# A change to a kernel

A Trainium2 kernel in raw Bass. Each change is traced through the code before it is run; then its result is given, and at the end why.

## The inputs

From the reference program:

~~~python
D_MODEL = 2048
BATCH = 1
SEQ = 256
DEPTH = 1
HEAD_DIM = 128
BRANCH_W = D_MODEL // 2
N_BRANCH = 3
NSA_HEADS = BRANCH_W // HEAD_DIM
NSA_KV_HEADS = NSA_HEADS // 4
NSA_GROUP = NSA_HEADS // NSA_KV_HEADS
CMP_BLOCK = 32
CMP_STRIDE = 16
SEL_BLOCK = 64
SEL_TOPK = 16
WINDOW = 512
Q_BLOCK = 128
SEL_QCHUNK = 16
SB_HEADS = BRANCH_W // HEAD_DIM
HG_DK = 128
HG_DV = 128
HG_HEADS = BRANCH_W // HG_DV
HG_CHUNK = 64
D_FF = 256 * ((8 * D_MODEL // 3 + 255) // 256)
CONV_W = 3
REL_BUCKETS = 32
REL_MAX_DIST = 128
EPS = 1e-6
NEG = -1e30
TINY = 1e-30
NSA_Q = NSA_HEADS * HEAD_DIM
NSA_KV = NSA_KV_HEADS * HEAD_DIM
NSA_GATE = 3 * NSA_HEADS
SB_W = SB_HEADS * HEAD_DIM
HG_KW = HG_HEADS * HG_DK
HG_VW = HG_HEADS * HG_DV
SPLIT_SIZES = (NSA_Q,) + (NSA_KV,) * 6 + (NSA_GATE,) + (SB_W,) * 3 + (HG_KW, HG_KW, HG_VW, HG_VW, N_BRANCH * D_MODEL)
IN_COLS = sum(SPLIT_SIZES)
N_HEADS = 4
BRANCH_WIDTH = N_HEADS * HEAD_DIM
N_BRANCHES = 4
DIFF_DIM = HEAD_DIM // 2
IDX_HEADS = 16
def setup_inputs(seed=0):
    out = dict(first_inputs(seed))
    for name, value in second_inputs(seed + 1).items():
        if name != "x":
            out[name + "_2"] = value
    return out
def setup_inputs(seed=0):
    import zlib
    import numpy as np
    out = dict(_drawn_inputs(seed))
    spreads = {}
    factors = {'norm_attn': 3.96,
     'nsa_q_gain': 8.0,
     'nsa_k_gain': 8.0,
     'cmp_pos': 8.0,
     'rel_bias': 7.347,
     'hg_norm_gain': 8.0,
     'norm_ffn': 4.158,
     'conv_b': 4.206,
     'diff_lq1_2': 64.0,
     'diff_lk1_2': 6.183,
     'diff_lq2_2': 42.048,
     'diff_lk2_2': 31.096,
     'diff_subln_w_2': 42.788,
     'norm_w_2': 3.713,
     'fox_b_f_2': 8.0}
    for name, (base, spread) in spreads.items():
        noise = np.random.default_rng([zlib.crc32(name.encode()), seed]).standard_normal(out[name].shape)
        drawn = base * np.exp(spread * noise) if base else spread * noise
        out[name] = jnp.asarray(drawn.astype(out[name].dtype))
    for name, factor in factors.items():
        out[name] = (out[name] * factor).astype(out[name].dtype)
    return out
~~~

## The kernel

This version passes the check below. Parts that the changes do not touch are left out, as marked.

~~~python
from contextlib import ExitStack
import math
import concourse.bass as bass
import numpy as np
from concourse import mybir
F32 = mybir.dt.float32
F32R = mybir.dt.float32r
I32 = mybir.dt.int32
ALU = mybir.AluOpType
ACT = mybir.ActivationFunctionType
AX = mybir.AxisListType.X
T = 256
P = 128
D = 2048
KT = D // P
# ... lines 16 to 30 left out
SEG = 384
# ... lines 32 to 105 left out
C_EPS = 0
C_ID = C_EPS + 1
C_NEG1, C_LE, C_SBM = (C_ID + i * P for i in range(1, 4))
C_HGM = C_SBM + SEG
C_GT = C_HGM + 7 * P
C_ROW = C_GT + P
N_CONST = C_ROW + 1
# ... lines 113 to 125 left out
def build(nc, wstream, xT_d, const_d, vec_d, tab_d, hot_d, out):
    bias_d = nc.dram_tensor("bias_scratch", (N_BROW, P, PITCH), F32, kind="Internal").ap()
    row_d = nc.dram_tensor("row_scratch", (N_BROW, SEG), F32, kind="Internal").ap()
    x1_d = nc.dram_tensor("x1_scratch", (P, KT, T), F32, kind="Internal").ap()
    x2_d = nc.dram_tensor("x2_scratch", (P, KT, T), F32, kind="Internal").ap()
    gate_d = nc.dram_tensor("gate_scratch", (6, 4, 2, P, 512), F32, kind="Internal").ap()
    with ExitStack() as ctx:
        base = (nc.sbuf_base + 63) // 64 * 64
        TILE = T * 4
# ... lines 135 to 140 left out
        top = [o_small]
        def at(name, shape, offset, dt=F32):
            return nc.alloc_sbuf_tensor_at(name, shape, dt, offset=offset)
        def small(name, cols, dt=F32):
            t = at(name, [P, cols], top[0], dt)
            top[0] += (cols * 4 + 31) // 32 * 32
# ... lines 147 to 154 left out
        SCR = at("scratch", [P, KT * T], o_ar + 76 * TILE)
        XT = at("XT", [P, KT, T], o_ar + 76 * TILE)
        GL = at("GL", [P, KT * T], o_hl)
        XV = [[at(f"XV{i}{j}", [P, 8, P], o_ar + a * TILE, F32R) for j, a in enumerate(two)] for i, two in enumerate(((8, 72), (12, 16)))]
# ... lines 159 to 164 left out
        SCRR = at("scratch_r", [P, KT * T], o_ar + 76 * TILE, F32R)
# ... lines 166 to 177 left out
        XG = [XT, A[:, 72:88, :], GL[:, :].rearrange("p (k t) -> p k t", t=T), XT2]
        U_STEP = (16, 32, 36)
        UX = [at(f"UX{i}", [P, KT + d, T], o_ar + a * TILE, F32R) for i, (a, d) in enumerate(zip((40, 24, 8), U_STEP))]
        UH = [u[:, 0:KT, :] for u in UX]
        UL = [u[:, d:d + KT, :] for u, d in zip(UX, U_STEP)]
# ... lines 183 to 189 stand in the diff
        tab = small("tab", N_BROW)
        btile = [small(f"btile{i}", SEG) for i in range(2)]
        rstd = small("rstd", T)
        o_gates = top[0]
# ... lines 194 to 197 left out
        sc = small("sc", 32)
        st = small("st", 32)
# ... lines 200 to 205 left out
        top8 = small("top8", 16)
        lam = small("lam", 16)
        gring = [[SCR[:, 3072 + t * 512:3584 + t * 512] for t in range(2)], [A[:, 56:58, :].rearrange("p a t -> p (a t)"), at("gates_vc", [P, 2 * T], o_gates)[:, :]]]
        assert top[0] <= nc.sbuf_usable_end, (top[0], nc.sbuf_usable_end)
# ... lines 210 to 216 stand in the diff
        def token_half(h):
            return slice(h * P, h * P + P)
        sums = [M[:, b, 0:T] for b in (5, 5, 0, 5)]
        def early_bank(r, j):
# ... lines 221 to 241 left out
        def gate_blocks(g):
            k = (g - B_G) // 4
            first = B_G + 16 * (k // 4) + 8 * (k % 4 // 2) + k % 2
            return slice(first, first + 8, 2) if B_G <= g < B_Y else slice(g, g + 4)
# ... lines 246 to 269 left out
 att_s att_logit att_max att_exp att_p att_pt att_ptc att_o att_out
 head_sq sum_hi head_ss head_ln head_rstd""".split()
# ... lines 272 to 280 left out
        class Step:
            def __init__(self, eng, sem):
                self.eng, self.sem, self.n, self.it, self.per = eng, sem, 0, 0, 0
            def mark(self, ins):
                ins.then_inc(self.sem, 1)
                self.n += 1
                return ins
            def hold(self):
                self.eng.wait_ge(self.sem, self.n + self.it * self.per)
            def link(self, ins):
                self.mark(ins)
                self.hold()
# ... lines 293 to 311 left out
        def fourth(k):
            return slice(k * 512, k * 512 + 512)
# ... lines 314 to 336 left out
        LAST = slice(KT - 4, KT)
# ... lines 338 to 368 left out
            o = (V_ATTN, V_FFN, V_N2, V_FIN)[r]
            return vec[:, o + c:o + c + 1] if isinstance(c, int) else vec[:, bass.ds(c + o, 1)]
        def sb_buf(h):
            o = (h % 2) * 4 * SEG
            return [SCR[:, o + i * SEG:o + (i + 1) * SEG] for i in range(4)]
# ... lines 374 to 379 stand in the diff
        @block.sync
        def _(sp):
            def load(n, slot):
                g = group_of(n) if isinstance(n, int) else None
                if g is None:
# ... lines 385 to 393 left out
            def reload(n, slot, turn, i, j):
# ... lines 395 to 425 left out
            sp.dma_start(cst[:, C_ID:], const_d[:, C_ID:]).then_inc(s["const_in"], 16)
# ... lines 427 to 450 left out
            for h in range(2):
                for k, (a, b) in enumerate(zip(OUT_AT, OUT_AT[1:])):
# ... lines 453 to 457 left out
        def _(pool):
# ... lines 459 to 482 left out
            def quarter(k):
                return slice(4 * k, 4 * k + 4)
# ... lines 485 to 514 left out
            for half, done in enumerate((8, 16)):
                pool.wait_ge(s["xd_done"], done)
                h = slice(8 * half, 8 * half + 8)
# ... lines 518 to 543 left out
        def _(pe):
            def mm3(ps, w, mh, ml, slot, first, last, **kw):
                pe.matmul(ps, whi[slot][:, w], mh, start=first, stop=False, **kw)
                pe.matmul(ps, whi[slot][:, w], ml, start=False, stop=False, **kw)
                return pe.matmul(ps, wlo[slot][:, w], mh, start=False, stop=last, **kw)
# ... lines 549 to 558 left out
            def cols(t):
                return slice(t * P, (t + 1) * P)
# ... lines 561 to 575 left out
            def project(n0, count, mh, ml, fresh=None):
                u0 = use(n0)
                def body(n, slot, turn, i, j):
# ... lines 579 to 618 left out
            def unit_block(ps, n, k0, total, xh, xl):
# ... lines 620 to 622 left out
                for t in range(2):
                    bank = ps[t].rearrange("p (c f) -> p c f", c=4)
# ... lines 625 to 630 left out
            def merged_turn(sem, done, free, mg, u, banks):
# ... lines 632 to 634 left out
                for t in range(2):
                    for c in range(4):
                        o, to = u * 1024 + t * 512 + c * P, (c % 2) * T + t * P
                        ins = turn(banks[c // 2][:, to:to + P], mg[:, o:o + P])
# ... lines 639 to 655 left out
            def pair(n0, sem, marks, mh, mx, between=None, after=None):
                u0 = use(n0)
                pe.wait_ge(s["evac_done"], u0 - 1)
                for part, (count, ks) in enumerate(marks):
                    pe.wait_ge(sem, count)
                    for b in range(2):
                        if part == 0:
# ... lines 663 to 665 left out
                        if part == len(marks) - 1:
# ... lines 667 to 669 left out
                        if after and after[0] == (part, b):
# ... lines 671 to 688 left out
            def norm_sums(r):
                bank = sums[r]
                if r != 0:
                    pe.wait_ge(s["acc_ready"], r)
                    ins = pe.matmul(bank, ones, sqsum[:, :], start=True, stop=r != 2)
                if r in (0, 2):
                    pe.wait_ge(s["ones_in"], 1)
                    pe.wait_ge(s["sq_sum"], 5 if r == 0 else 8)
                    ins = pe.matmul(bank, ones, SQ[r][:, 0, :], start=r == 0, stop=True)
# ... lines 698 to 708 left out
                    ins = group(early_bank(r, j), range(KT), KT, cols, lambda k: UH[r][:, k, :], lambda k: ux(r, k), n % RING)
                    ins.then_inc(s["gemm_done"], 1)
            def sum_parts(bank, hi, lo):
                pe.matmul(bank, ones_r[:, :], hi, start=True, stop=False)
# ... lines 713 to 718 stand in the diff
            def piece(n, q):
                pe.wait_ge(*piece_done("lo", n, q))
                if n:
                    ins = group(early_bank(0, n), range(4 * q, 4 * q + 4), KT, cols, lambda k: UH[0][:, k, :], lambda k: ux(0, k), n)
# ... lines 723 to 732 left out
            for h in range(2):
                pe.wait_ge(*half_done("lo", h))
# ... lines 735 to 754 left out
            for b in range(6):
                c = slice(b * 512, (b + 1) * 512)
                ins = sum_parts(M[:, b, :], nsa_hi[:, c], SCRR[:, c])
# ... lines 758 to 780 left out
            for j in range(2):
                ins = turn(M[:, 5, j * 30:j * 30 + 30], SCR[0:30, 768 + j * P:768 + (j + 1) * P], 30)
# ... lines 783 to 792 left out
            advance(1)
            pe.wait_ge(s["head_sq"], 2)
            pe.matmul(M[:, 0, 0:30], ones, gl[:, 0:30], start=True, stop=True).then_inc(s["head_ss"], 1)
            advance(1)
            pe.wait_ge(s["cmp_ready"], 1)
# ... lines 798 to 804 stand in the diff
                pe.matmul(M[:, 0, 0:T + 16], q1, KB[:, g, :], start=True, stop=True)
                pe.matmul(M[:, 0, T + 16:SEG + 32], q0, KB[:, g, 0:P + 16], start=True, stop=True)
                pe.matmul(M[:, 1, 0:T], q1, A[:, 16 + g, :], start=True, stop=True)
                pe.matmul(M[:, 1, T:SEG], q0, A[:, 16 + g, 0:P], start=True, stop=True).then_inc(s["att_s"], 1)
            nsa_scores(0)
            for h in range(HEADS):
                g = h // 4
# ... lines 812 to 821 stand in the diff
                    nsa_scores(h + 1)
                advance(1)
                pe.wait_ge(s["att_ptc"], h + 1)
                if h:
                    pe.wait_ge(s["att_out"], h)
# ... lines 827 to 841 left out
            for h in range(HEADS):
# ... lines 843 to 847 left out
                for part in sb_parts(h):
                    pe.matmul(M[:, b, 0:SEG], negge[:, :], part, start=False, stop=False, skip_group_check=True)
                pe.matmul(M[:, b, P:T], C(C_NEG1), lm[:, T:SEG], start=False, stop=True,
# ... lines 851 to 862 left out
            for lv in range(8):
                if lv == 0:
# ... lines 865 to 868 left out
                    for b in range(4):
                        c = slice(b * 512, (b + 1) * 512)
                        ins = sum_parts(M[:, 2 + b, :], diag_hi[:, c], SCRR[:, c])
# ... lines 872 to 877 left out
                for h in range(HEADS):
                    w = slice(h * P, h * P + P)
# ... lines 880 to 887 left out
            for h in range(HEADS):
                o, w = M[:, h // 2, (h % 2) * T:(h % 2) * T + T], slice(h * P, h * P + P)
# ... lines 890 to 895 left out
            for b in range(4):
                c = slice(b * 512, (b + 1) * 512)
# ... lines 898 to 969 left out
            for t in range(2):
                ins = turn(M[:, 4, t * 32:t * 32 + 20], A[64:84, 56, t * P:t * P + P], 20, 64)
# ... lines 972 to 974 left out
            pe.matmul(M[:, 5, 0:2], ones, lam[:, 0:2], start=True, stop=True).then_inc(s["fox_mm"], 1)
# ... lines 976 to 978 left out
            le = C(C_LE)
            ls = lsf[:, 24:32]
            pe.matmul(M[:, 4, 0:4], le, ls[:, 0:4], start=True, stop=True)
            pe.matmul(M[:, 4, 4:8], ones, ls[:, 0:4], start=True, stop=False)
# ... lines 983 to 986 left out
            for h in range(HEADS2):
# ... lines 988 to 990 left out
                pe.matmul(o[:, P:T], l0, ones, start=True, stop=False)
# ... lines 992 to 995 left out
            for h in range(IDX_HEADS):
                r = slice(64 * (h % 2), 64 * (h % 2) + 64)
# ... lines 998 to 1006 left out
            def scores(i):
                kind, h = i // HEADS2, i % HEADS2
                b0 = (0, 36, 24, 12)[kind]
                for c in range(2 if kind == 2 else 1):
                    r = slice(64 * c, 64 * c + 64) if kind == 2 else slice(0, P)
# ... lines 1012 to 1015 left out
            scores(0)
            advance(TOPK_STEPS)
            for i in range(4 * HEADS2):
                kind, h = i // HEADS2, i % HEADS2
# ... lines 1020 to 1029 stand in the diff
                if i == 3 * HEADS2:
                    pe.wait_ge(s["head_sq"], 4)
                    for b in range(2):
                        c = slice(b * 512, (b + 1) * 512)
                        ins = sum_parts(M[:, 4 + b, :], diff_hi[:, c], SCRR[:, c])
# ... lines 1035 to 1070 left out
            def turn_last(t):
                pe.wait_ge(s["fin_copy"], t + 1)
                for c in range(4):
                    ins = turn(gps[t][:, c * P:c * P + P], last_tok[t][:, c * P:c * P + P])
# ... lines 1075 to 1083 left out
            for c in range(4):
                pe.matmul(M[:, 1, c * P:c * P + P], XT2[:, KT - 4 + c, token_half(1)], ident, start=c == 0, stop=False, is_transpose=True)
# ... lines 1086 to 1091 left out
            pe.matmul(M[:, 2, 0:P], ones, sqt[:, token_half(0)], start=True, stop=True).then_inc(s["ss_ready"], 1)
# ... lines 1093 to 1097 left out
            pe.matmul(M[:, 5, 0:1], sqsum[:, token_half(1)], ones[:, 0:1], start=True, stop=True).then_inc(s["ss_ready"], 1)
            pe.wait_ge(s["rstd_ready"], 5)
            pe.matmul(M[:, 3, 0:P], rstd[:, P:P + 1].to_broadcast([P, P]), ident, start=True, stop=True).then_inc(s["fin_row"], 1)
            turn_last(1)
        @block.scalar
        def _(act):
            me = Step(act, s["act_step"])
            f = act.activation
            def split(n, slot, turn):
                if isinstance(n, int) and group_of(n) == B_V0:
                    act.wait_ge(v0_sem(slot), 32)
                act.wait_ge(raw_in[slot], (turn + 1) * 16)
                f(whi[slot][:, :], raw[slot][:, :], ACT.Copy).then_inc(s["hi_ready"], 1)
            def ahead(n, slot, turn):
# ... lines 1112 to 1114 left out
                if isinstance(n, int) and n + AHEAD == N_BLOCKS - 1:
                    hi, full = whi[s2 % RING], raw[s2 % RING]
                    act.wait_ge(half_in, 48)
                    f(last_half(hi[:, :], 0), last_half(full[:, :], 0), ACT.Copy).then_inc(s["hi_piece"], 1)
                    act.wait_ge(raw_in[s2 % RING], (turn + s2 // RING + 1) * 16)
                    f(last_half(hi[:, :], 1), last_half(full[:, :], 1), ACT.Copy).then_inc(s["hi_ready"], 1)
                    return
                split(n + AHEAD, s2 % RING, turn + s2 // RING)
            def plain(n0, count, take=None):
                def body(n, slot, turn, i, j):
                    ahead(n, slot, turn)
                    if take:
                        take(n, (use(n0) + j) % 2, i, j, turn - (n0 + j) // RING)
# ... lines 1128 to 1150 left out
            def high(r, k):
                act.wait_ge(s["hp_ready"], 4 * r + k + 1)
                c = slice(4 * k, 4 * k + 4)
# ... lines 1154 to 1171 left out
            def high_piece(n, q):
                act.wait_ge(piece_sem(n, q), 16)
                f(whi[n][:, fourth(q)], raw[n][:, fourth(q)], ACT.Copy).then_inc(piece_done("hi", n, q)[0], 1)
# ... lines 1175 to 1191 left out
            for h in range(2):
                act.wait_ge(raw_in[3] if h else half_in, 16)
                c = slice(1024 * h, 1024 * h + 1024)
                f(whi[3][:, c], raw[3][:, c], ACT.Copy).then_inc(half_done("hi", h)[0], 1)
# ... lines 1196 to 1246 left out
            SE = SCR[:, 0:768]
# ... lines 1248 to 1251 left out
            def nsa_exps(h):
                act.wait_ge(s["att_max"], h + 1)
                seg = [SE[:, 0:T], SE[:, SEG:SEG + T], SE[:, T:SEG], SE[:, SEG + T:768], sc[:, 0:15], sc[:, 16:23]]
# ... lines 1255 to 1258 left out
            for h in range(HEADS):
                advance(2)
                act.wait_ge(s["att_pt"], h + 1)
# ... lines 1262 to 1402 left out
            def hi(pair, b):
# ... lines 1404 to 1474 left out
            for i in range(4 * HEADS2):
                b0 = (0, 36, 24, 12)[i // HEADS2]
                advance(2)
                act.wait_ge(s["att_pt"], HEADS + i + 1)
# ... lines 1479 to 1533 left out
        def _(dve):
            me = Step(dve, s["dve_step"])
            tt, ts, stt = dve.tensor_tensor, dve.tensor_scalar, dve.scalar_tensor_tensor
            def split(n, slot, turn):
                dve.wait_ge(s["hi_ready"], n + 1)
                if isinstance(n, int) and n == N_NSA - 1:
                    w = whi[slot][:, :].rearrange("p (k c) -> p k c", c=P)
                    r = raw[slot][:, :].rearrange("p (k c) -> p k c", c=P)
                    tt(w[:, :, 32:56], r[:, :, 0:24], w[:, :, 0:24].bitcast(F32), ALU.subtract).then_inc(s["lo_ready"], 1)
                    return
                tt(wlo[slot][:, :], raw[slot][:, :], whi[slot][:, :].bitcast(F32), ALU.subtract).then_inc(s["lo_ready"], 1)
            def ahead(n, slot, turn):
# ... lines 1546 to 1548 left out
                if isinstance(n, int) and n + AHEAD == N_BLOCKS - 1:
                    for h in range(2):
                        hi, lo, full = (last_half(v[s2 % RING][:, :], h) for v in (whi, wlo, raw))
                        dve.wait_ge(s["hi_ready"] if h else s["hi_piece"], N_BLOCKS if h else 11)
                        tt(lo, full, hi.bitcast(F32), ALU.subtract).then_inc(s["lo_ready"] if h else s["lo_piece"], 1)
# ... lines 1554 to 1645 left out
            def fold(d, a, done):
                tt(d[:, 0:a, :], d[:, 0:a, :], d[:, a:2 * a, :], ALU.add).then_inc(s["sq_sum"], 1)
                if a > 1:
                    dve.wait_ge(s["sq_sum"], done)
            def normed(r, k, sem):
                c = slice(4 * k, 4 * k + 4)
                if r == 0:
                    for i in range(4 * k, 4 * k + 4):
                        ins = stt(NM[0][:, i, :], XT[:, i, :], gain(0, i), rstd[:, :], ALU.mult, ALU.mult)
# ... lines 1655 to 1657 left out
            def low(r, k):
                dve.wait_ge(s["hh_ready"], 4 * r + k + 1)
                c = slice(4 * k, 4 * k + 4)
                tt(HL[:, c, :], NM[r][:, c, :], HH[:, c, :].bitcast(F32), ALU.subtract).then_inc(s["h_ready"], 1)
            def early_low(r, count, c):
                dve.wait_ge(s["xg_h"], count)
                tt(pick_tiles(UL[r], c), pick_tiles(XG[r], c), pick_tiles(UH[r], c).bitcast(F32), ALU.subtract).then_inc(s["xg_l"], 1)
            def pick_tiles(view, c):
                return view[:, c, :] if isinstance(c, slice) else pick_tile(view, c)
            def early(r, n0, take):
                if r:
                    ahead(n0, n0 % RING, n0 // RING)
                if r == 2:
                    dve.wait_ge(s["sq_ready"], 6)
                    for i, a in enumerate((4, 2, 1)):
# ... lines 1673 to 1692 left out
            def square_up(r, x, i):
                me.hold()
                me.link(tt(sqsum[:, :], sqsum[:, :], sqt[:, :], ALU.add))
                me.mark(tt(sqt[:, :], x, x, ALU.mult))
                if isinstance(i, int) and i == KT - 1:
                    summed(r)
                ins = ts(pick_tile(XG[r], i), x, gain(r, i), None, ALU.mult)
                if r == 1 or r == 2 and i % 4 == 3:
                    ins.then_inc(s["xg_ready"], 1)
            def no_squares():
                dve.memset(sqt[:, :], 0.0)
                me.mark(dve.memset(sqsum[:, :], 0.0))
            def summed(r):
                me.hold()
                tt(sqsum[:, :], sqsum[:, :], sqt[:, :], ALU.add).then_inc(s["acc_ready"], 1)
            def rest(dst, src, hi, n):
                dve.wait_ge(s["sum_hi"], n)
                return tt(dst, src, hi.bitcast(F32), ALU.subtract)
# ... lines 1711 to 1713 left out
            dve.memset(ones, 1.0)
            dve.memset(cst[:, C_EPS:C_EPS + 1], EPS).then_inc(s["ones_in"], 1)
            dve.wait_ge(s["gains_in"], 16)
            def low_piece(n, q):
                dve.wait_ge(*piece_done("hi", n, q))
                c = fourth(q)
                tt(wlo[n][:, c], raw[n][:, c], whi[n][:, c].bitcast(F32), ALU.subtract).then_inc(piece_done("lo", n, q)[0], 1)
            def x_low(i):
                dve.wait_ge(*x_done("xg_h", "x_high", i))
                stt(UL[0][:, i, :], XT[:, i, :], gain(0, i), UH[0][:, i, :].bitcast(F32), ALU.mult, ALU.subtract
# ... lines 1724 to 1735 left out
            for h in range(2):
                dve.wait_ge(*half_done("hi", h))
                c = slice(1024 * h, 1024 * h + 1024)
                tt(wlo[3][:, c], raw[3][:, c], whi[3][:, c].bitcast(F32), ALU.subtract).then_inc(half_done("lo", h)[0], 1)
            def add_squares(k):
# ... lines 1741 to 1743 left out
                tt(SQ[0][:, 0:4, :], SQ[0][:, 0:4, :], SQ[0][:, 4 * k:4 * k + 4, :], ALU.add).then_inc(s["sq_sum"], 1)
# ... lines 1745 to 1754 left out
            at[0] = EARLY[0]
            advance(B_V0 + 3 - EARLY[0])
            values(0, 3)(at[0], None, 0, 0)
            ahead(at[0], at[0] % RING, at[0] // RING)
# ... lines 1759 to 1764 stand in the diff
            advance(1)
            tt(SCR[:, 0:2048], tiles(0, 8), tiles(0, 8), ALU.mult)
            tt(SCR[:, 2048:2560], tiles(12, 14), tiles(12, 14), ALU.mult)
            me.mark(tt(SCR[:, 2560:3072], tiles(16, 18), tiles(16, 18), ALU.mult))
            advance(1)
            me.hold()
            rest(SCRR[:, 0:3072], SCR[:, 0:3072], nsa_hi[:, :], 1).then_inc(s["head_sq"], 1)
            advance(1)
            for j in range(2):
                src = tiles(8 + 2 * j, 10 + 2 * j).rearrange("p (g t) -> p g t", g=KV)
                dst = blkF[:, j, :, 0:30].rearrange("p l (g n) -> p l g n", g=KV)
                for g in range(KV):
                    for lh in range(2):
                        view = src[:, g, 16 * lh:16 * lh + 16 * N_CMP].rearrange("p (n l) -> p l n", l=16)
                        pos = vec[:, V_POS + j * CMP_L + 16 * lh:V_POS + j * CMP_L + 16 * lh + 16]
                        ins = tt(dst[:, 16 * lh:16 * lh + 16, g, :], view, pos.unsqueeze(2).to_broadcast([P, 16, N_CMP]), ALU.add)
                ins.then_inc(s["blk_f"], 1)
            advance(1)
            for j in range(2):
                dve.wait_ge(s["blk_h"], j + 1)
                tt(blkX[:, j, :, 32:64], blkF[:, j, :, :], blkX[:, j, :, 0:32].bitcast(F32), ALU.subtract).then_inc(s["blk_l"], 1)
            advance(3)
            dve.wait_ge(s["head_rstd"], 1)
            for a, b, g in ((0, 8, V_QG), (12, 14, V_KG + 1), (16, 18, V_KG + 2)):
# ... lines 1789 to 1792 left out
                ins = stt(d, x, vec[:, g:g + 1], r, ALU.mult, ALU.mult)
# ... lines 1794 to 1801 left out
            me.link(tt(x, x, M[0:30, 0, 0:T], ALU.add))
            me.link(tt(x2, x, x, ALU.mult))
            me.link(ts(x2, x2, 0.044715, 1.0, ALU.mult, ALU.add))
# ... lines 1805 to 1813 left out
            for c, (t, k) in enumerate(((1, 1), (1, 2), (0, 1), (0, 2), (1, 0), (0, 0))):
                if c == 5:
                    ins = ts(g6[:, :, c], gv[:, t, :, k], cst[:, C_ROW:C_ROW + 1], None, ALU.mult)
# ... lines 1817 to 1820 left out
            me.mark(dve.memset(sc[:, :], 0.0))
# ... lines 1822 to 1824 left out
            stt(KB[:, :, 0:15], pair[0], vec[:, V_KG:V_KG + 1], pair[1], ALU.mult, ALU.mult).then_inc(s["cmp_ready"], 1)
            me.hold()
            advance(1)
            SE = SCR[:, 0:768]
            def nsa_logits(h):
# ... lines 1830 to 1832 left out
                stt(SE[:, 0:T], M[:, 0, 16:T + 16], SCALE, bt[:, 0:T], ALU.mult, ALU.add)
                stt(SE[:, T:SEG], M[:, 0, T + 32:SEG + 32], SCALE, bt[:, T:SEG], ALU.mult, ALU.add)
                stt(SE[:, SEG:768], M[:, 1, 0:SEG], SCALE, bt[:, :], ALU.mult, ALU.add)
                stt(sc[:, 0:15], M[:, 0, 0:15], SCALE, bt[:, 31:T:16], ALU.mult, ALU.add)
                stt(sc[:, 16:23], M[:, 0, T + 16:T + 23], SCALE, bt[:, T + 31:SEG:16], ALU.mult, ALU.add).then_inc(s["att_logit"], 1)
                dve.wait_ge(s["att_logit"], h + 1)
                se = SE.rearrange("p (b c) -> p b c", b=2)
                max_rows(st[:, 16:18], se[:, :, 0:T])
                max_rows(st[:, 18:20], se[:, :, T:SEG])
                max_rows(st[:, 20:21], sc[:, 0:15])
                me.link(max_rows(st[:, 21:22], sc[:, 16:23]))
                ts(st[:, 0:6], st[:, 16:22], -1.0, None, ALU.mult).then_inc(s["att_max"], 1)
            nsa_logits(0)
            for h in range(HEADS):
                dve.wait_ge(s["att_exp"], h + 1)
                if at[0] == V_GROUPS[2] + 3:
# ... lines 1849 to 1857 stand in the diff
                    nsa_logits(h + 1)
                advance(1)
            dve.wait_ge(s["evac_done"], use(B_HG))
            ts(tiles(20, 28), tiles(20, 28), SCALE, None, ALU.mult).then_inc(s["sb_q"], 1)
            def logs(h):
                ln, rz, lm = sb_buf(h)[0:3]
                dve.wait_ge(s["sb_lg"], h + 1)
                hi, lo = sb_parts(h)
                me.link(tt(lm, rz, ln, ALU.add))
                tt(hi, lm, cst[:, C_SBM:C_SBM + SEG], ALU.mult)
                me.link(tt(lm, lm, cst[:, C_SBM:C_SBM + SEG], ALU.mult))
                tt(lo, lm, hi.bitcast(F32), ALU.subtract).then_inc(s["sb_lm"], 1)
# ... lines 1870 to 1872 left out
            for h in range(HEADS):
                aa = sb_buf(h)[3]
                dve.wait_ge(s["sb_a"], h + 1)
                stt(aa, aa, 3e38, cst[:, C_SBM:C_SBM + SEG], ALU.min, ALU.mult).then_inc(s["sb_am"], 1)
                if h + 1 < HEADS:
                    logs(h + 1)
                if h in (4, 6):
                    t = h // 2 - 2
                    dve.wait_ge(s["gemm_done"], B_HG + 24)
                    me.mark(dve.tensor_copy(by_head(HQ[:, t * HALF:(t + 1) * HALF]), heads_of(tiles(44, 52), t)))
# ... lines 1883 to 1885 left out
            for t in range(2):
                ins = stt(by_head(HF[:, t * HALF:(t + 1) * HALF]), heads_of(tiles(52, 60), t), 0.0, heads_of(SCR[:, 0:2048], t),
                          ALU.min, ALU.subtract)
            me.link(ins)
            def to_seam(lv):
                m = 1 << lv
                if lv == 7:
                    ends = by_head(HF[:, 0:HALF])[:, :, P - 1:P].to_broadcast([P, HEADS, P])
                    ins = tt(by_head(KS), ends, by_head(HF[:, 0:HALF]), ALU.subtract)
                else:
                    ins = tt(ks(m), seams(m), firsts(HF, m), ALU.subtract)
# ... lines 1897 to 1899 left out
            for lv in range(8):
# ... lines 1901 to 1907 left out
                if lv == 7:
                    mask = C(C_GT).bitcast(I32).unsqueeze(1).to_broadcast([P, HEADS, P])
                    me.link(dve.copy_predicated(by_head(AA1), mask, by_head(AA0)))
                    tt(by_head(AA0), by_head(AA0), C(C_LE).unsqueeze(1).to_broadcast([P, HEADS, P]), ALU.mult).then_inc(s["hg_a"], 1)
# ... lines 1912 to 1919 left out
                else:
                    tt(ks(m), ks(m), firsts(HK, m), ALU.mult)
                    tt(qs(m), qs(m), seconds(HQ, m), ALU.mult).then_inc(s["hg_x2"], 1)
                    me.link(tt(seconds(HF, m), seconds(HF, m), seams(m), ALU.add))
                if lv == 0:
                    advance(1)
                    rest(SCRR[:, 0:2048], SCR[:, 0:2048], diag_hi[:, :], 2).then_inc(s["hg_kl"], 1)
                advance(HG_STEP - 1)
                if lv == 0:
                    dve.wait_ge(s["hg_d"], 1)
                    for aa, b in ((AA0, 2), (AA1, 4)):
                        ins = tt(by_head(aa), by_head(M[:, b:b + 2, :].rearrange("p a b -> p (a b)")),
                                 ident.unsqueeze(1).to_broadcast([P, HEADS, P]), ALU.mult)
# ... lines 1933 to 1939 left out
            me.link(stt(tiles(44, 52), tiles(44, 52), vec[:, V_HG:V_HG + 1], tiles(36, 44), ALU.mult, ALU.mult))
            tt(tiles(44, 52), tiles(44, 52), tiles(68, 76), ALU.mult).then_inc(s["hg_out"], 1)
            dve.wait_ge(s["hg_out"], 1)
            def operand(n):
                o = (0, 20, 44)[n]
                dve.wait_ge(s["o_h"], n + 1)
                tt(OL[n % 2][:, :, :], A[:, o:o + 8, :], OH[n % 2][:, :, :].bitcast(F32), ALU.subtract).then_inc(s["o_l"], 1)
            def product(y, out, total, unit, first, gate, mg, tmp):
                tt(mg if first else tmp, y, gate, ALU.mult).then_inc(out, 1)
                if not first:
                    dve.wait_ge(out, unit + 1)
                    tt(mg, mg, tmp, ALU.add).then_inc(total, 1)
            def gated1(b, u):
                unit, c = N_U * b + u, slice(u * 1024, (u + 1) * 1024)
# ... lines 1954 to 1958 left out
            def unit_low(u):
                dve.wait_ge(s["mg_h"], u + 1)
                tt(unit_tiles(HL, u), M[:, 4:6, :].rearrange("p b (a t) -> p (b a) t", a=2), unit_tiles(HH, u).bitcast(F32), ALU.subtract
                   ).then_inc(s["mg_l"], 1)
            def residual(r, x):
                def take(n, u0, i, j):
# ... lines 1965 to 1967 left out
                    me.link(tt(d, d, bank[:, T:2 * T], ALU.add))
                    tt(d, d, bank[:, 0:T], ALU.add).then_inc(s["evac_done"], 1)
# ... lines 1970 to 1991 left out
            def take_split(n, slot, turn, i, j):
                take(n, use(B_O), i, j)
                ahead(n, slot, turn)
# ... lines 1995 to 2003 left out
            def taps(u, i, j, pair):
# ... lines 2005 to 2009 left out
                me.link(stt(c[:, 1:T], product[:, 0:T - 1], col(1), c[:, 1:T], ALU.mult, ALU.add))
                stt(c[:, 2:T], product[:, 0:T - 2], col(0), c[:, 2:T], ALU.mult, ALU.add).then_inc(s["f_taps"], 1)
# ... lines 2012 to 2020 left out
            def ffn_low(pair, b):
# ... lines 2022 to 2024 left out
                tt(l, cbuf[:, b, 0, :], h.bitcast(F32), ALU.subtract).then_inc(s["f_lo"], 1)
# ... lines 2026 to 2039 left out
            def down_tile(half, c):
# ... lines 2041 to 2045 left out
                me.link(tt(d, d, bank[:, T:2 * T], ALU.add))
                tt(d, d, bank[:, 0:T], ALU.add).then_inc(s["xd_done"], 1)
# ... lines 2048 to 2062 left out
            early_low(2, 4 + KT + 1, slice(0, 4))
            early_low(2, 4 + KT + 2, slice(4, 8))
            plain(B_DN + N_DN // 2 + 14, N_DN // 2 - 16)
            def with_gains2(k):
                dve.wait_ge(s["xd_done"], 4 * k + 4)
                for i in range(4 * k, 4 * k + 4):
                    ins = ts(XG[2][:, i, :], XR[:, i, :], gain(2, i), None, ALU.mult)
# ... lines 2070 to 2078 left out
            early_low(2, 4 + KT + 3, slice(8, 12))
            early_low(2, 4 + KT + 4, slice(12, 16))
# ... lines 2081 to 2089 left out
            tt(lsf[:, 0:8].rearrange("p (t h) -> p t h", t=2), tmv[:, :, 16:20],
               vec[:, V_BF:V_BF + 4].unsqueeze(1).to_broadcast([P, 2, 4]), ALU.add).then_inc(s["fs_ln"], 1)
            advance(1)
            dve.wait_ge(s["lam_e"], 1)
            me.link(tt(lam[:, 8:9], lam[:, 5:6], lam[:, 4:5], ALU.subtract))
            lambda_init = 0.8 - 0.6 * math.exp(0.0)
            me.link(ts(lam[:, 9:10], lam[:, 8:9], -lambda_init, None, ALU.add))
            dve.wait_ge(s["fs_ln"], 2)
            ls = lsf[:, 24:32]
            stt(ls, lsf[:, 0:8], 0.0, lsf[:, 16:24], ALU.min, ALU.subtract).then_inc(s["fs_ls"], 1)
            dve.wait_ge(s["fs_ls"], 1)
            ts(SCR[:, 0:1024].rearrange("p (a b) -> p a b", b=P), ls.unsqueeze(2).to_broadcast([P, 8, P]),
# ... lines 2102 to 2110 left out
            for h in range(HEADS2):
                o = M[:, h // 2, (h % 2) * T:(h % 2) * T + T]
                fb = foxb(h)
                stt(fb[:, 0:T], o, lsf[:, 36 + h:37 + h], mask[:, 0:T], ALU.add, ALU.add).then_inc(s["fs_bias"], 1)
                stt(fb[:, T:SEG], o[:, 0:P], lsf[:, 32 + h:33 + h], mask[:, T:SEG], ALU.add, ALU.add).then_inc(s["fs_bias"], 1)
            advance(1)
            acc = SCR[:, 768:768 + SEG]
            for h in range(IDX_HEADS):
# ... lines 2119 to 2125 left out
                stt(acc[:, 0:T], r[:, 0:T], w1, prev[:, 0:T], ALU.mult, ALU.add)
                stt(acc[:, T:SEG], r[:, T:SEG], w0, prev[:, T:SEG], ALU.mult, ALU.add).then_inc(s["ix_acc"], 1)
# ... lines 2128 to 2130 left out
            for r in range(TOPK // 8):
                for t, w in enumerate((slice(0, T), slice(T, SEG))):
                    ins = dve.max(top8[:, 8 * t:8 * t + 8], acc[:, w])
                me.link(ins)
                for t, w in enumerate((slice(0, T), slice(T, SEG))):
# ... lines 2136 to 2139 left out
            me.link(ts(acc, acc, -2e38, NEG, ALU.is_gt, ALU.mult))
            def stretch(i):
                kind = i // HEADS2
                n = 2 if kind == 2 else 1
                return kind, n, SCR[:, 2048:2048 + n * SEG]
            def logits(i):
                kind, n, E = stretch(i)
                dve.wait_ge(s["att_s"], HEADS + i + 1)
                if kind < 3:
# ... lines 2149 to 2153 left out
                for c in range(n):
                    ins = stt(E[:, c * SEG:(c + 1) * SEG], M[:, c, 0:SEG], SCALE if kind != 2 else 64.0 ** -0.5, bt[:, :], ALU.mult, ALU.add)
                ins.then_inc(s["att_logit"], 1)
                dve.wait_ge(s["att_logit"], HEADS + i + 1)
                if kind == 0:
                    me.link(tt(E, E, acc, ALU.add))
                e2 = E.rearrange("p (b c) -> p b c", b=n)
                smax = st[:, 16:20].rearrange("p (c t) -> p c t", t=2)
                max_rows(smax[:, 0:n, 0], e2[:, :, 0:T])
                me.link(max_rows(smax[:, 0:n, 1], e2[:, :, T:SEG]))
                ts(st[:, 0:2 * n], st[:, 16:16 + 2 * n], -1.0, None, ALU.mult).then_inc(s["att_max"], 1)
            def silu(b):
                dve.wait_ge(s["z_sig"], b + 1)
                me.mark(tt(z_tiles(b), z_tiles(b), z_gate(b), ALU.mult))
            def gated_out(b, heads):
                me.hold()
                dve.wait_ge(s["att_out"], HEADS + heads)
                tt(z_tiles(b), z_tiles(b), tiles(12 * b, 12 * b + 4), ALU.mult).then_inc(s["y_f"], 1)
            def y_low(b):
                dve.wait_ge(s["y_h"], Y_ORDER.index(b) + 1)
                w = slice(4 * b, 4 * b + 4)
                tt(YL[:, w, :], A[:, 58 + 4 * b:62 + 4 * b, :], YH[:, w, :].bitcast(F32), ALU.subtract).then_inc(s["y_l"], 1)
            logits(0)
            for i in range(4 * HEADS2):
                kind, n, E = stretch(i)
                dve.wait_ge(s["att_exp"], HEADS + i + 1)
# ... lines 2180 to 2191 stand in the diff
                    rest(SCRR[:, 0:1024], SCR[:, 0:1024], diff_hi[:, :], 4).then_inc(s["head_sq"], 1)
                if i + 1 < 4 * HEADS2:
                    logits(i + 1)
                advance(1)
                if i in (HEADS2, HEADS2 + 1):
# ... lines 2197 to 2206 left out
                if i in (3 * HEADS2 + 1, 3 * HEADS2 + 2):
                    b = i - 3 * HEADS2 - 1
                    dve.wait_ge(s["head_rstd"], 4)
                    me.mark(dve.reciprocal(SCR[:, b * 512:b * 512 + 512], SCR[:, b * 512:b * 512 + 512]))
            me.hold()
            me.link(stt(tiles(24, 28), tiles(24, 28), vec[:, V_SUB:V_SUB + 1], SCR[:, 0:1024], ALU.mult, ALU.mult))
            me.link(ts(tiles(24, 28), tiles(24, 28), 1.0 - lambda_init, None, ALU.mult))
# ... lines 2214 to 2220 left out
            def gated(i):
                n, c = i // N_Y2, slice((i % N_Y2) * 1024, (i % N_Y2 + 1) * 1024)
# ... lines 2223 to 2230 left out
            def turned_low(q):
                dve.wait_ge(s["mg_h"], N_U + q + 1)
                for c, bank in enumerate(turn_banks(q)):
                    k = 4 * q + 2 * c
                    ins = tt(HL[:, k:k + 2, :], bank.rearrange("p (a t) -> p a t", a=2), HH[:, k:k + 2, :].bitcast(F32), ALU.subtract)
# ... lines 2236 to 2250 left out
            me.link(tt(d, d, gps[0][:, :].rearrange("p (c t) -> p c t", c=4), ALU.add))
            me.link(tt(last_sq.rearrange("p (c t) -> p c t", c=4), d, d, ALU.mult))
            me.link(tt(last_sq[:, 0:T], last_sq[:, 0:T], last_sq[:, T:2 * T], ALU.add))
            me.link(tt(sqt[:, w], last_sq[:, 0:P], last_sq[:, P:T], ALU.add))
            dve.wait_ge(s["acc_ready"], 3)
            tt(sqt[:, w], sqt[:, w], sqsum[:, w], ALU.add).then_inc(s["fin_sq"], 1)
            me.mark(tt(d, d, four, ALU.mult))
            dve.wait_ge(s["ln_ready"], 4)
            dve.reciprocal(rstd[:, 0:P], rstd[:, 0:P]).then_inc(s["rstd_ready"], 1)
            me.hold()
# ... lines 2261 to 2266 left out
            ts(rstd[:, P + 2:P + 3], M[:, 5, 0:1], 1.0 / D, EPS, ALU.mult, ALU.add).then_inc(s["fin_sq"], 1)
# ... lines 2268 to 2279 left out
def _constants():
    c = np.zeros((P, N_CONST), np.float32)
    i = np.arange(P)
    r, q = i[:, None], i[None, :]
    c[:, C_ID:C_ID + P] = r == q
# ... lines 2285 to 2371 left out
    ins = {"wstream": stream, "xT": np.ascontiguousarray(a["x"][0].reshape(T, KT, P).transpose(2, 1, 0)),
           "consts": const, "vecs": vec, "tables": tab, "onehot": hot}
# ... lines 2374 to 2379 left out
~~~

## The check

Each version is built for the chip and then run in the instruction-level simulator with its race detector on. The run must end, and the outputs must be finite and agree with the reference within bounds. A version can fail by a data race, a semaphore race, a deadlock, NaN or inf, wrong values, a read of memory that it has not written, or a refusal by the build. The simulator fills memory that was never written with NaN and refuses most reads of bytes that still belong to an earlier tile. The race detector takes semaphore waits and drains, with what follows from them, as order. Queue order serves between TensorE's matmuls and transposes, except in the row-tile case below; on another engine it does not order a compute instruction's write after an earlier compute instruction's read, whatever the distance. It also counts as data races, when nothing orders them, two engines on one PSUM bank and 32-partition quadrant, reads included; two matmuls from different row tiles of one tiling mode into one bank and quadrant; and two Pool instructions in which different Q7 cores both read or both write the same 16 partitions, the cores being counted from each operand's start partition. A wait on an engine's compute instruction covers its earlier compute instructions. Most reads of SBUF or PSUM bytes last written under another tensor's name are refused, padding included.

## Change 1, to the kernel above

~~~diff
--- before.py
+++ after.py
@@ -183,7 +183,9 @@
         NM = [XG[0], XG[1], A[:, 60:76, :], A[:, 40:56, :]]
         SQ = [A[:, 24:40, :], None, A[:, 24:32, :]]
         KB = A[:, 68:71, :].rearrange("p a t -> p (a t)")[:, 0:2 * (T + 16)].rearrange("p (g k) -> p g k", g=KV)
+        o_cst = top[0]
         cst = small("cst", N_CONST)
+        ident_r = at("cst_r", [P, N_CONST], o_cst, F32R)[:, C_ID:C_ID + P]
         vec = small("vec", N_VEC)
         negge = small("negge", P, F32R)
         ones_r = small("ones_r", P, F32R)
@@ -210,7 +212,7 @@
         sqsum, sqt = gates, vc
         def C(c, n=P):
             return cst[:, c:c + n]
-        ones, ident = ones_r[:, :].bitcast(F32), C(C_ID)
+        ones, ident = ones_r[:, :].bitcast(F32), ident_r.bitcast(F32)
         gps = [ctx.enter_context(nc.psum_tensor(f"gemm{i}", [P, 512], F32)) for i in range(2)]
         M = ctx.enter_context(nc.psum_tensor("mix", [P, 6, 512], F32))
         OUT_AT = (0, 2, 4, 8, 12, KT)
@@ -374,6 +376,8 @@
         def sb_parts(h):
             o = (h % 2) * 4 * SEG
             return SCRR[:, o:o + SEG], SCRR[:, o + SEG:o + 2 * SEG]
+        E_HI = 2304
+        E2_HI = (2816, 3840)
         MG1, tmp1 = tiles(52, 68), (tiles(68, 72), tiles(72, 76))
         MG2, tmp2 = tiles(16, 32), (tiles(32, 36), tiles(36, 40))
         block = ctx.enter_context(nc.Block())
@@ -713,6 +717,9 @@
                 return pe.matmul(bank, ones_r[:, :], lo, start=False, stop=True)
             def turn(ps, src, n=P, p0=0):
                 return pe.transpose(ps, src, ident[p0:p0 + n, p0:p0 + n])
+            def turn_parts(ps, hi, lo):
+                pe.matmul(ps, hi, ident_r, start=True, stop=False)
+                return pe.matmul(ps, lo, ident_r, start=False, stop=True)
             pe.wait_ge(s["warm_zero"], 1)
             for i in range(N_WARM):
                 pe.matmul(M[:, 5, 0:T], A[:, 20, 0:P], A[:, 20, :], start=True, stop=True)
@@ -798,7 +805,6 @@
             pe.wait_ge(s["gate_ready"], 1)
             pe.wait_ge(s["nsa_qk"], 1)
             PT, PC = SCR[:, 1024:1024 + 768], SCR[:, 2048:2048 + T]
-            SE = SCR[:, 0:768]
             def nsa_scores(h):
                 g = h // 4
                 q0, q1 = A[:, h, 0:P], A[:, h, P:T]
@@ -812,10 +818,10 @@
                 advance(2)
                 pe.wait_ge(s["att_p"], h + 1)
                 for b in range(2):
-                    e = SE[:, b * SEG:(b + 1) * SEG]
-                    turn(M[:, 4 + b, 0:P], e[:, T:SEG])
-                    turn(M[:, 4 + b, P:T], e[:, 0:P])
-                    turn(M[:, 4 + b, T:SEG], e[:, P:T])
+                    hi, lo = (SCRR[:, o + b * SEG:o + (b + 1) * SEG] for o in (E_HI, 0))
+                    turn_parts(M[:, 4 + b, 0:P], hi[:, T:SEG], lo[:, T:SEG])
+                    turn_parts(M[:, 4 + b, P:T], hi[:, 0:P], lo[:, 0:P])
+                    turn_parts(M[:, 4 + b, T:SEG], hi[:, P:T], lo[:, P:T])
                 turn(M[0:N_CMP, 4, SEG:512], sc[:, 16:31])
                 turn(M[0:N_CMP, 5, SEG:512], sc[:, 0:15]).then_inc(s["att_pt"], 1)
                 if h + 1 < HEADS:
@@ -1020,10 +1026,11 @@
                 b0 = (0, 36, 24, 12)[kind]
                 advance(2)
                 pe.wait_ge(s["att_p"], HEADS + i + 1)
-                e = SCR[:, 2048:2048 + SEG]
-                turn(M[:, 2, 0:P], e[:, T:SEG])
-                turn(M[:, 2, P:T], e[:, 0:P])
-                turn(M[:, 2, T:SEG], e[:, P:T]).then_inc(s["att_pt"], 1)
+                lo = SCRR[:, 2048:2048 + SEG]
+                hi1, hi0 = SCRR[:, E2_HI[0]:E2_HI[0] + T], SCRR[:, E2_HI[1]:E2_HI[1] + P]
+                turn_parts(M[:, 2, 0:P], hi0, lo[:, T:SEG])
+                turn_parts(M[:, 2, P:T], hi1[:, 0:P], lo[:, 0:P])
+                turn_parts(M[:, 2, T:SEG], hi1[:, P:T], lo[:, P:T]).then_inc(s["att_pt"], 1)
                 if i + 1 < 4 * HEADS2:
                     scores(i + 1)
                 advance(1)
@@ -1759,6 +1766,7 @@
             at[0] += 1
             advance(1)
             dve.wait_ge(s["const_in"], 32)
+            me.link(dve.tensor_copy(ident_r, C(C_ID)))
             stt(negge[:, :], C(C_LE), -1.0, ident, ALU.add, ALU.subtract)
             tt(sel[:, :], ident[:, 0:24], ident[:, 32:56], ALU.add)
             dve.memset(blkF[:, :, :, 30:32], 0.0)
@@ -1849,9 +1857,16 @@
                     value_half(2, 0)
                 me.link(dve.reciprocal(st[:, 16:22], st[:, 8:14]))
                 me.link(tt(st[:, 24:30], st[:, 16:22], gate6[:, h * 6:h * 6 + 6], ALU.mult))
-                seg = [SE[:, 0:T], SE[:, SEG:SEG + T], SE[:, T:SEG], SE[:, SEG + T:768], sc[:, 0:15], sc[:, 16:23]]
-                for i, e in enumerate(seg):
-                    ins = ts(e, e, st[:, 24 + i:25 + i], None, ALU.mult)
+                part = [slice(0, T), slice(SEG, SEG + T), slice(T, SEG), slice(SEG + T, 768)]
+                for i, w in enumerate(part):
+                    ins = ts(SCRR[:, E_HI:E_HI + 768][:, w], SE[:, w], st[:, 24 + i:25 + i], None, ALU.mult)
+                me.mark(ins)
+                for i, e in enumerate((sc[:, 0:15], sc[:, 16:23])):
+                    ts(e, e, st[:, 28 + i:29 + i], None, ALU.mult)
+                me.hold()
+                for i, w in enumerate(part):
+                    ins = stt(SCRR[:, w], SE[:, w], st[:, 24 + i:25 + i],
+                              SCRR[:, E_HI:E_HI + 768][:, w].bitcast(F32), ALU.mult, ALU.subtract)
                 ins.then_inc(s["att_p"], 1)
                 advance(2)
                 if h + 1 < HEADS:
@@ -2180,12 +2195,17 @@
                 me.link(dve.reciprocal(st[:, 16:16 + 2 * n], st[:, 8:8 + 2 * n]))
                 if kind == 2:
                     me.link(ts(st[:, 18:20], st[:, 18:20], lam[:, 9:10], None, ALU.mult))
-                for t, w in enumerate((slice(0, T), slice(T, SEG))):
-                    ins = ts(E[:, w], E[:, w], st[:, 16 + t:17 + t], None, ALU.mult)
-                if kind == 2:
-                    me.link(ins)
-                    for t, (a, b) in enumerate(((0, T), (T, SEG))):
-                        ins = stt(E[:, a:b], E[:, SEG + a:SEG + b], st[:, 18 + t:19 + t], E[:, a:b], ALU.mult, ALU.add)
+                for t, (a, b) in enumerate(((0, T), (T, SEG))):
+                    w, hi = slice(a, b), E2_HI[t]
+                    if kind == 2:
+                        me.link(ts(E[:, w], E[:, w], st[:, 16 + t:17 + t], None, ALU.mult))
+                        me.link(stt(E[:, w], E[:, SEG + a:SEG + b], st[:, 18 + t:19 + t], E[:, w], ALU.mult, ALU.add))
+                        me.link(dve.tensor_copy(SCRR[:, hi:hi + b - a], E[:, w]))
+                        ins = tt(SCRR[:, 2048 + a:2048 + b], E[:, w], SCRR[:, hi:hi + b - a].bitcast(F32), ALU.subtract)
+                    else:
+                        me.link(ts(SCRR[:, hi:hi + b - a], E[:, w], st[:, 16 + t:17 + t], None, ALU.mult))
+                        ins = stt(SCRR[:, 2048 + a:2048 + b], E[:, w], st[:, 16 + t:17 + t], SCRR[:, hi:hi + b - a].bitcast(F32),
+                                  ALU.mult, ALU.subtract)
                 ins.then_inc(s["att_p"], 1)
                 advance(2)
                 if i == 3 * HEADS2:
~~~

### Trace

1. Hunks in order.
   - Names: `o_cst` is saved before `small("cst", N_CONST)`; a second tensor `cst_r` (F32R) lies on the same bytes, and `ident_r` is its columns C_ID to C_ID+127.
   - `ident` becomes `ident_r.bitcast(F32)`.
   - Constants `E_HI = 2304`, `E2_HI = (2816, 3840)` in scratch columns.
   - `turn_parts` is two matmuls against `ident_r`.
   - PE loses its local `SE`; the NSA turns read SCRR hi/lo into banks M 4 and 5.
   - Second attention turns read SCRR hi/lo into bank M 2.
   - DVE: a linked `tensor_copy(ident_r, C(C_ID))`.
   - DVE NSA: hi by `ts`, lo by `stt`, one `mark`, one `hold`, then `att_p`.
   - DVE second attention: hi/lo per t, with links, then `att_p`.

2. Space and alias. `cst_r` has N_CONST columns of 4 bytes at `o_cst`, exactly the range `small` reserves for `cst`, so `top[0]` does not grow. The start of `ident_r` is `o_cst + 4`, since C_ID is 1. The Trainium skill's SBUF page asks that an operand start at a multiple of its element size, 4 bytes here. Legal.

3. Who writes the identity under `cst_r`? The DMA `sp.dma_start(cst[:, C_ID:], const_d[:, C_ID:])` writes it as `cst`. DVE waits `const_in` at 32, then copies C(C_ID) onto `ident_r`, the same bytes. The read still finds `cst` as last writer and the write moves the 128 columns to `cst_r`. An exact overlap is harmless: each element is read and written at its own address. 0 and 1 survive F32R rounding. The next line `stt(negge[:, :], C(C_LE), -1.0, ident, ...)` reads the new name after `me.link`. C_LE, C_NEG1, C_GT and the masks start at C_ID+128 or later, so they remain `cst`. No printed line still reads C(C_ID) as `cst` afterwards.

4. Does another engine read `ident` before the copy? The first printed PE use is `turn(M[:, 5, j * 30:...], SCR[0:30, 768...], 30)`. Before it in PE order stands `sum_parts(M[:, b, :], nsa_hi[:, c], SCRR[:, c])`, whose low half comes from the `rest` that increments `head_sq`, and that instruction follows the copy on DVE. The wait line itself is left out, but the passing sum needs that operand, and a wait there covers the earlier copy. Pool and ACT bodies are mostly left out; no printed line of theirs reads `ident`. The extra `link` raises the DVE step count by one, and `hold` uses `self.n`, which follows it.

5. `turn_parts` semantics. `matmul(ps, hi, ident_r, start=True, stop=False)` gives hi.T @ I, the transpose; the lo matmul adds lo.T with `stop=True`. Both operands are F32R. In bank M 4, the group at 0:P is closed before P:T starts. The skill's PSUM page says `first_mm` clears bits over the whole bank, not data; since the previous group is complete, its data stays. The lo matmul finds its own columns set by the hi matmul and adds. The remaining `turn(M[0:N_CMP, 4, SEG:512], ...)` comes after all three groups and touches columns 384 to 511. No open group is cut.

6. NSA head 0 on DVE. Are the buffers disjoint? SE is 0 to 767, PT 1024 to 1791, PC 2048 to 2303, hi 2304 to 3071, gring[0] from 3072. Disjoint. Column map: part 0 is 0:256, part 1 is 384:640, part 2 is 256:384, part 3 is 640:768, with st 24 to 27. The old list had the same order, and sc keeps st 28 and 29. PE reads `hi[:, T:SEG]` for b=1 at 2304+384+256, which is part 3. Matches.

7. Order inside the head. Four `ts` write hi; `me.mark(ins)` is on the fourth; two `ts` on sc follow; `me.hold()` waits the mark, which covers the other three. Only then does `stt(SCRR[:, w], SE[:, w], ..., hi, mult, subtract)` read hi and overwrite SE in place, so the read of SE by `ts` is ordered before the write. SE is read as `scratch`, just written by ACT's exps under that name; the output becomes `scratch_r`. `att_p` is on the last `stt` and covers the sc scalings.

8. Head 0 to head 1, and a middle head. Does DVE overwrite lo while PE still reads it? PE performs the turns, then `nsa_scores(h + 1)`, whose last matmul increments `att_s`. `nsa_logits(h+1)` reads M bank 0 from those matmuls; its opening wait is left out but is needed for that read. PE matmuls complete in program order by the skill's TensorE page, so the turns are done. logits rewrites 0:256, 256:384 and 384:768 as SCR, restoring all 768 columns to `scratch` before ACT reads them. hi of head 1 is written later still. The st columns 24 to 29 of head 1 also come after PE passed `att_p`. For h = 7, hi remains in 2304 to 3071 until sb_buf(1), columns 1536 to 3071, is filled; the sb chain starts from PE scores issued after head 7's turns. Closed by the printed PE order.

9. Bank conflict in 4 and 5? The turns still write before `att_pt`, and the copies that follow signal `att_ptc`, which PE waits before continuing. The instruction count grew, but the increment still stands on the final transpose. Closed.

10. Second attention, i = 0 (kind 0, n = 1). E is 2048 to 2431. t=0: hi at 2816 to 3071, linked, then lo in place over 2048 to 2303; t=1: hi at 3840 to 3967, linked, lo over 2304 to 2431. Scalars are st 16 and 17. PE reads hi1 at 2816 with length T, hi0 at 3840 with length P; lo slices agree. The last `stt` carries `att_p`, covering t=0's lo.

11. i = 8 (kind 2, n = 2). E is 2048 to 2815, which ends where hi1 begins. Scale, combine, copy to hi are each linked; the final `tt` reads E as SCR and hi as SCRR, and writes lo over E[:, w]. t=1 reads E[:, 640:768], which t=0 has not renamed. At i = 12 logits rewrites 2048 to 2431 as SCR; `rest(SCRR[:, 0:1024], ...)` does not meet the hi areas. i = 15 has no following scores; the hi remains until a later user of the region.

12. Are 2816 to 3071 and 3840 to 3967 idle in this phase? `acc` is 768 to 1151, and the linear cumulative scratch 0 to 1023. gring[0][1] is SCR 3584 to 4095 and includes 3840 to 3967. Its gate loads for the second stage, `foxb(h)` and the second PT are in left-out lines. The printed lines show no concurrent writer, so this remains the open risk: a prefetched gate load would be a race or a name refusal. The printed `gated(i)` stands after the attention loop.

13. Values. hi plus lo keeps the product to about twice the F32R mantissa; multiplying by 1 and adding in fp32 adds no more than a rounding. The probabilities feed the same matmuls as before. The removed PE `SE` has no remaining printed reader in that body.

14. Weighing. No printed line fails: names, waits, banks and operands close. The riskiest new access is hi0 at 3840 inside the gate ring range, closed only as far as `att_s` orders reuse within the loop; other users are unseen. For the identity, `me.link(dve.tensor_copy(ident_r, C(C_ID)))` closes the alias. The forecast is a pass, with the remaining doubt on a race over hidden scratch users.

Verdict before the run: it passes the check (chance of passing: 77 in 100).

### Result

The version passed the check.

## Why change 1 passed

A near version read memory that it had not written, or went out of bounds:

~~~text
RuntimeError: Attempt to read data for sbuf tensor cst_88 (id: 45) accessed memory that's potentially conflicting with
  - cst_r_89 (line 143, 
~~~

From that version to this one:

~~~diff
--- before.py
+++ after.py
@@ -213,5 +213,5 @@
         def C(c, n=P):
             return cst[:, c:c + n]
-        ones, ident = ones_r[:, :].bitcast(F32), C(C_ID)
+        ones, ident = ones_r[:, :].bitcast(F32), ident_r.bitcast(F32)
         gps = [ctx.enter_context(nc.psum_tensor(f"gemm{i}", [P, 512], F32)) for i in range(2)]
         M = ctx.enter_context(nc.psum_tensor("mix", [P, 6, 512], F32))
@@ -1767,5 +1767,5 @@
             advance(1)
             dve.wait_ge(s["const_in"], 32)
-            me.link(dve.tensor_copy(ident_r, ident))
+            me.link(dve.tensor_copy(ident_r, C(C_ID)))
             stt(negge[:, :], C(C_LE), -1.0, ident, ALU.add, ALU.subtract)
             tt(sel[:, :], ident[:, 0:24], ident[:, 32:56], ALU.add)
@@ -1866,5 +1866,6 @@
                 me.hold()
                 for i, w in enumerate(part):
-                    ins = stt(SCRR[:, w], SE[:, w], st[:, 24 + i:25 + i], SCR[:, E_HI:E_HI + 768][:, w], ALU.mult, ALU.subtract)
+                    ins = stt(SCRR[:, w], SE[:, w], st[:, 24 + i:25 + i],
+                              SCRR[:, E_HI:E_HI + 768][:, w].bitcast(F32), ALU.mult, ALU.subtract)
                 ins.then_inc(s["att_p"], 1)
                 advance(2)
@@ -2201,8 +2202,9 @@
                         me.link(stt(E[:, w], E[:, SEG + a:SEG + b], st[:, 18 + t:19 + t], E[:, w], ALU.mult, ALU.add))
                         me.link(dve.tensor_copy(SCRR[:, hi:hi + b - a], E[:, w]))
-                        ins = tt(SCRR[:, 2048 + a:2048 + b], E[:, w], SCR[:, hi:hi + b - a], ALU.subtract)
+                        ins = tt(SCRR[:, 2048 + a:2048 + b], E[:, w], SCRR[:, hi:hi + b - a].bitcast(F32), ALU.subtract)
                     else:
                         me.link(ts(SCRR[:, hi:hi + b - a], E[:, w], st[:, 16 + t:17 + t], None, ALU.mult))
-                        ins = stt(SCRR[:, 2048 + a:2048 + b], E[:, w], st[:, 16 + t:17 + t], SCR[:, hi:hi + b - a], ALU.mult, ALU.subtract)
+                        ins = stt(SCRR[:, 2048 + a:2048 + b], E[:, w], st[:, 16 + t:17 + t], SCRR[:, hi:hi + b - a].bitcast(F32),
+                                  ALU.mult, ALU.subtract)
                 ins.then_inc(s["att_p"], 1)
                 advance(2)
~~~

The easiest place to break is the second name on the constants. `cst_r` lies on the bytes of `cst`, and `me.link(dve.tensor_copy(ident_r, C(C_ID)))` makes the 128 identity columns belong to `cst_r`. The deciding rule is the check's own: most reads of bytes last written under another tensor's name are refused. The copy may still read `C(C_ID)`, because the DMA wrote those bytes as `cst`. Every later use must go through `cst_r`, and `ones, ident = ones_r[:, :].bitcast(F32), ident_r.bitcast(F32)` redirects them all at once, PE's `turn` included.

The near version kept `ident` as `C(C_ID)`. Its copy `me.link(dve.tensor_copy(ident_r, ident))` was therefore legal, but the next DVE line, `stt(negge[:, :], C(C_LE), -1.0, ident, ALU.add, ALU.subtract)`, then read renamed bytes as `cst`. The message names a read of `cst_88` in conflict with `cst_r_89`; that this `stt` was the refused read is likely, since the message does not name the instruction. Because `ident` now means `cst_r`, the copy's source had to become `C(C_ID)`; otherwise it would read bytes never written under that name (not run).

The other columns, such as `C_LE` and `C_SBM`, are not overwritten and stay `cst`.

The trace in hindsight. The forecast was right. Step 3 decided it: it names the DMA as writer under `cst`, the copy as the change of name, and the `stt` after `me.link` as the first reader under `cst_r`. 

Step 4 rested on a left-out wait before the first `sum_parts`, and step 8 on the left-out opening wait of `nsa_logits`. Step 12 left open whether a gate load or another user meets scratch columns 2816 to 3071 and 3840 to 3967. The pass settles these doubts for the checker, not for the chip.

To carry over. When a second tensor name is laid over live bytes and written, check that the copy reads the old name and that every later read, aliases such as `ident` included, uses the new one until the bytes are rewritten under the old name.
